# A change to a kernel

A Trainium2 kernel in raw Bass. Each change is traced through the code before it is run; then its result is given, and at the end why.

## The inputs

From the reference program:

~~~python
D_MODEL = 1024
BATCH = 1
SEQ = 1024
DEPTH = 1
MEM_LEN = 256
EPS = 1e-6
SB_HEADS = 16
SB_HEAD_DIM = 64
SB_WIDTH = SB_HEADS * SB_HEAD_DIM
SB_BLOCK = 128
SSD_EXPAND = 2
SSD_INNER = SSD_EXPAND * D_MODEL
SSD_HEAD_DIM = 64
SSD_HEADS = SSD_INNER // SSD_HEAD_DIM
SSD_GROUPS = 4
SSD_HEADS_PER_GROUP = SSD_HEADS // SSD_GROUPS
SSD_STATE = 128
SSD_CONV = 4
SSD_CHUNK = 128
SSD_CONV_DIM = SSD_INNER + 2 * SSD_GROUPS * SSD_STATE
MEM_HEADS = 4
MEM_HEAD_DIM = 256
MEM_WIDTH = MEM_HEADS * MEM_HEAD_DIM
N_BRANCHES = 3
D_FF = 4 * D_MODEL
IN_SIZES = (3 * SB_WIDTH, SSD_INNER, SSD_CONV_DIM, SSD_HEADS, MEM_WIDTH, N_BRANCHES * D_MODEL)
D_IN_PROJ = int(sum(IN_SIZES))
SPLIT_POINTS = tuple(int(v) for v in np.cumsum(IN_SIZES)[:-1])
kernel_name = "hybrid_gated_stickbreak_ssd_memxattn_block"
_drawn_inputs = setup_inputs
def setup_inputs(seed: int = 0) -> dict:
    key = jax.random.key(seed)
    ks = jax.random.split(key, 24)
    nrm = jax.random.normal
    f32 = jnp.float32
    def gain(k, n):
        return 1.0 + 0.05 * nrm(k, (DEPTH, n), f32)
    dt0 = jnp.exp(jax.random.uniform(ks[6], (DEPTH, SSD_HEADS), f32, minval=np.log(1e-3), maxval=np.log(1e-1)))
    dt_bias = dt0 + jnp.log(-jnp.expm1(-dt0))
    return {
        "x": nrm(ks[0], (BATCH, SEQ, D_MODEL), f32),
        "mem": nrm(ks[1], (BATCH, MEM_LEN, D_MODEL), f32),
        "norm_mix_pre": gain(ks[2], D_MODEL),
        "w_in": nrm(ks[3], (DEPTH, D_MODEL, D_IN_PROJ), f32) * D_MODEL ** -0.5,
        "conv_w": nrm(ks[4], (DEPTH, SSD_CONV, SSD_CONV_DIM), f32) * SSD_CONV ** -0.5,
        "conv_b": 0.02 * nrm(ks[5], (DEPTH, SSD_CONV_DIM), f32),
        "dt_bias": dt_bias,
        "a_log": jnp.log(jax.random.uniform(ks[7], (DEPTH, SSD_HEADS), f32, minval=1.0, maxval=16.0)),
        "d_skip": 1.0 + 0.1 * nrm(ks[8], (DEPTH, SSD_HEADS), f32),
        "ssd_norm": gain(ks[9], SSD_INNER),
        "norm_mem": gain(ks[10], D_MODEL),
        "w_mem_kv": nrm(ks[11], (DEPTH, D_MODEL, 2 * MEM_WIDTH), f32) * D_MODEL ** -0.5,
        "w_sb_out": nrm(ks[12], (DEPTH, SB_WIDTH, D_MODEL), f32) * SB_WIDTH ** -0.5,
        "w_ssd_out": nrm(ks[13], (DEPTH, SSD_INNER, D_MODEL), f32) * SSD_INNER ** -0.5,
        "w_mem_out": nrm(ks[14], (DEPTH, MEM_WIDTH, D_MODEL), f32) * MEM_WIDTH ** -0.5,
        "w_o": nrm(ks[15], (DEPTH, D_MODEL, D_MODEL), f32) * D_MODEL ** -0.5,
        "norm_mix_post": gain(ks[16], D_MODEL),
        "norm_mlp_pre": gain(ks[17], D_MODEL),
        "w_up": nrm(ks[18], (DEPTH, D_MODEL, D_FF), f32) * D_MODEL ** -0.5,
        "w_down": nrm(ks[19], (DEPTH, D_FF, D_MODEL), f32) * D_FF ** -0.5,
        "norm_mlp_post": gain(ks[20], D_MODEL),
    }
def setup_inputs(seed=0):
    import zlib
    import numpy as np
    out = dict(_drawn_inputs(seed))
    spreads = {}
    factors = {'conv_b': 16.615, 'norm_mem': 8.0, 'd_skip': 7.632, 'ssd_norm': 8.0}
    for name, (base, spread) in spreads.items():
        noise = np.random.default_rng([zlib.crc32(name.encode()), seed]).standard_normal(out[name].shape)
        drawn = base * np.exp(spread * noise) if base else spread * noise
        out[name] = __import__('jax').numpy.asarray(drawn.astype(out[name].dtype))
    for name, factor in factors.items():
        out[name] = (out[name] * factor).astype(out[name].dtype)
    return out
~~~

## The kernel

This version passes the check below. Parts that the changes do not touch are left out, as marked.

~~~python
from contextlib import ExitStack, contextmanager
from dataclasses import dataclass
from typing import Any
import concourse.bass as bass
from concourse import mybir
F32 = mybir.dt.float32
F32R = mybir.dt.float32r
ALU = mybir.AluOpType
ACT = mybir.ActivationFunctionType
AX_X = mybir.AxisListType.X
P = 128
D = 1024
KB = D // P
S = 1024
TB = S // P
HALF = 512
M = 256
MB = M // P
# ... lines 19 to 21 left out
GB = 4
MEM_HEADS = 4
MEM_SCALE = 256.0 ** -0.5
CONV = 4
# ... lines 26 to 69 left out
def norm_to_feature_major(nc, name, src, tokens, gain, xh, xl, consts):
    n_pairs = tokens // P // 2
    with stage(nc) as ctx:
        def sb(n, shape, dt=F32):
            return ctx.enter_context(nc.sbuf_tensor(f"{name}_{n}", shape, dt))
        def sem(n):
            return nc.alloc_semaphore(f"{name}_{n}")
# ... lines 77 to 91 left out
        def _(sp):
# ... lines 93 to 98 left out
        def _(act):
# ... lines 100 to 115 left out
        def _(dve):
# ... lines 117 to 140 left out
        def _(pe):
# ... lines 142 to 149 left out
class Ring:
    def __init__(self, nc, name, consts, raw, hi, lo):
        self.ones = consts["one"]
        self.raw, self.hi, self.lo = raw, hi, lo
        s = [nc.alloc_semaphore(f"{name}_{n}{i}") for n in ("loaded", "hi", "split", "used")
# ... lines 155 to 159 left out
def round_weights(nc, pool, ring, i, s):
    pool.wait_ge(ring.loaded[s], i * 16 + 16)
    pool.wait_ge(ring.used[s], i)
    nc.gpsimd.tensor_tensor(ring.hi[:, s].rearrange("p k n -> p (k n)"), ring.raw[:, s],
                            ring.ones[:].broadcast_to([P, D]), ALU.mult).then_inc(ring.hi_done[s], 1)
# ... lines 165 to 180 left out
def front(nc, ctx, a, proj, qk, kv, decay, table, dt_out, kept, xh, xl, consts):
    def sem(n):
        return nc.alloc_semaphore(f"fr_{n}")
    TILES, N_KV, Q = TB + MB, 2 * KB, KB // 2
    RAW, SLOTS, BACK = 4, 2, 5
    S1, S2, S3, A22, S4 = range(BACK)
    FIRST_COLS, LAST_COLS = slice(0, HALF), slice(HALF, S)
    LOWER, UPPER = slice(0, Q), slice(Q, KB)
    BLOCK_PAIRS = [(b, b + 1) for b in (*range(2, Z0 + Z_EARLY, 2), *range(MQ0, G0, 2))]
    PAIRS = len(BLOCK_PAIRS)
    N_SPLIT = sum(b < V0 for b, _ in BLOCK_PAIRS)
    FIRST_PAIR_ITEM = 2 + N_KV
    PRODUCTS = (1, 5, 2, 6, 7, 4, 3)
    T_ITEMS = (2, 5, 8, 11)
    def layout(stack, view, dt):
        def sb(n, shape, dt):
            return stack.enter_context(nc.sbuf_tensor(f"fr_{view}{n}", shape, dt))
        return {"t2": sb("t2", [P, 2, Q, HALF], dt), "t3": sb("t3", [P, 2, Q, HALF], dt), "t4": sb("t4", [P, 2, Q, HALF], dt),
                "w": sb("w", [P, RAW, D], F32), "fh": sb("fh", [P, SLOTS, D], F32R), "fl": sb("fl", [P, SLOTS, D], F32R),
                "back": sb("back", [P, 2 * BACK, HALF], dt), "sums": sb("sums", [P, 2, S], dt),
                "tiles": sb("tiles", [P, 4, S], dt), "hi": sb("hi", [P, 2, S], dt), "p1": sb("p1", [P, 2, HALF], F32)}
# ... lines 202 to 204 left out
    def small(n, shape, dt=F32):
        return ctx.enter_context(nc.sbuf_tensor(f"fr_{n}", shape, dt))
# ... lines 207 to 225 left out
    stats, gains, warm = small("stats", [P, 3, TILES]), small("gains", [P, 2, KB]), small("warm", [P, 1])
# ... lines 227 to 231 left out
    kv_tile = small("kvout", [P, 2, M])
    acc = ctx.enter_context(nc.psum_tensor("fr_ps", [P, 8, HALF], F32))
    def two_banks(b):
        return acc[:, b:b + 2].rearrange("p a n -> p (a n)")
    turned = [two_banks(4), two_banks(6)]
    ps_dtT = [acc[0:32, 3], acc[0:32, 6]]
# ... lines 238 to 244 stand in the diff
    squared, rooted, inverted, normed = sem("squared"), sem("rooted"), sem("inverted"), sem("normed")
    turned_done, gained, u_hi, u_split = sem("turned"), sem("gained"), sem("uhi"), sem("usplit")
    gains_loaded = sem("gains")
    w_loaded = [sem(f"wld{s}") for s in range(RAW)]
    first_rounded, first_w_split, first_used = sem("firstw"), sem("firstws"), sem("firstused")
    first_hi, first_lo, first_stored = sem("firsthi"), sem("firstlo"), sem("firstst")
    kv_hi, kv_split, kv_used, kv_out = (sem(n) for n in ("kvhi", "kvsplit", "kvused", "kvout"))
# ... lines 252 to 263 left out
        sem(n) for n in ("p1copied", "c11", "u2", "u3", "u4", "c22", "c21", "c12"))
# ... lines 265 to 296 left out
    def sync(sp, early_loads):
        def load_tile(i):
            if i >= 4:
                sp.wait_ge(normed, i - 3)
            src = a["x"][columns(i), :] if i < TB else a["mem"][columns(i - TB), :]
            sp.dma_start(x_tile[:, i % 4], src).then_inc(x_loaded[i % 4], 16)
        def load_item(n):
# ... lines 304 to 312 left out
            if n < 2:
                src = a["w_in"][n]
            elif n < FIRST_PAIR_ITEM:
                src = a["w_mem_kv"][n - 2]
            else:
                src = a["w_in"][BLOCK_PAIRS[(n - FIRST_PAIR_ITEM) // 2][n % 2]]
            sp.dma_start(raw_of(n), src).then_inc(w_loaded[n % RAW], 16)
        def store_kv(m):
            sp.wait_ge(kv_out, m + 1)
            sp.dma_start(kv[m], kv_tile[:, m % 2]).then_inc(kv_stored[m % 2], 16)
        def store_first():
            for b in range(2):
                sp.wait_ge(first_hi, b + 1)
                sp.dma_start(qk[0, b], hi_tiles[:, b].bitcast(F32)).then_inc(first_stored, 16)
                sp.wait_ge(first_lo, b + 1)
# ... lines 328 to 352 left out
        for dst, src in ((gains[:, 0], a["norm_mix_pre"]), (gains[:, 1], a["norm_mem"])):
# ... lines 354 to 361 left out
        for dst, src in ((wd, a["w_dt"]), (bias_row, a["dt_bias"].broadcast_to([P, 32])),
                         (a_row, a["a_log"].broadcast_to([P, 32]))):
# ... lines 364 to 389 left out
    def gpsimd(pool):
# ... lines 391 to 402 left out
        def weight_sums(c):
# ... lines 404 to 410 left out
            nc.gpsimd.tensor_tensor(sums[0], quarter_of(c, 1, 0), quarter_of(c, 1, 1), ALU.add).then_inc(summed_up, 1)
# ... lines 412 to 431 left out
        pool.wait_ge(u_split, TILES)
        nc.gpsimd.tensor_tensor(T2_raw, T3_raw, B11_raw, ALU.add).then_inc(t_far, 1)
# ... lines 434 to 437 left out
    def tensor(pe):
# ... lines 439 to 446 left out
        def piece(b, cols):
            half = cols.start // HALF
            out = acc[:, 2 * b + half, cols.start - half * HALF:cols.stop - half * HALF]
            for k in range(KB):
                for j, (l, r) in enumerate(split3((fh, xh), (fl, xl))):
                    last = nc.tensor.matmul(out, l[:, b, k * P:(k + 1) * P], r[:, k, cols],
                                            start=(k == 0 and j == 0), stop=(k == KB - 1 and j == 2))
            return last
        def pair_of(i):
# ... lines 456 to 466 stand in the diff
            for k in range(Q):
                for j, (l, r) in enumerate(split3(*zip(factor, moving))):
                    done = nc.tensor.matmul(bank(p, c), l[:, k * P:(k + 1) * P], r[:, k],
# ... lines 470 to 486 left out
                pe.wait_ge(t_split, 1)
            product(5, c, back_factor(S1), B12)
        def p2(c):
            if c:
                pe.wait_ge(c22_made, c)
                pe.wait_ge(u4_made, c)
            product(2, c, front_factor(c, 1), B21)
        def p6(c):
            pe.wait_ge(back_split[S2], c + 1)
            if c:
                pe.wait_ge(c11_made, c)
            else:
                pe.wait_ge(t_split, 2)
            product(6, c, back_factor(S2), T2)
        def p7(c):
            pe.wait_ge(back_split[S3], c + 1)
            if c:
                pe.wait_ge(u2_made, c)
            else:
                pe.wait_ge(t_split, 3)
                pe.wait_ge(kv_out, N_KV)
            product(7, c, back_factor(S3), T3)
        def p4(c):
            pe.wait_ge(back_split[A22], c + 1)
            if c:
                pe.wait_ge(u3_made, c)
            else:
# ... lines 514 to 522 left out
        def decays(h):
            for k in range(KB):
                for j, (l, r) in enumerate(split3((wdh, xh), (wdl, xl))):
# ... lines 526 to 530 left out
        for i in range(TB // 2):
            for n in range(2):
# ... lines 533 to 541 left out
                if 2 * i + n + 3 < TILES:
# ... lines 543 to 546 left out
        pe.wait_ge(gained, TILES)
        decays(1)
        pe.wait_ge(u_split, TILES)
        for m in range(N_KV):
            product_of_memory(m)
            if m == 3:
                pe.wait_ge(dtT_out, 2)
                pe.wait_ge(first_lo, 2)
# ... lines 555 to 577 left out
    def scalar(act):
# ... lines 579 to 592 left out
        def hi_of_first(b):
            act.wait_ge(first_used, b + 1)
            if b == 0:
                act.wait_ge(u_split, TILES)
                act.wait_ge(t_near, TB)
            nc.scalar.activation(hi_tiles[:, b], two_banks(2 * b), ACT.Copy).then_inc(first_hi, 1)
        def round_kv(m):
            n = m + 2
            act.wait_ge(w_loaded[n % RAW], loads_of(n))
            if m == 0:
                act.wait_ge(normed, TILES)
# ... lines 604 to 606 left out
                act.wait_ge(kv_used, m - 2)
            nc.scalar.activation(kv_slot(m)[0], raw_of(n), ACT.Copy).then_inc(kv_hi, 1)
        def evacuate_kv(m):
# ... lines 610 to 616 stand in the diff
                act.wait_ge(b12_stored, 32)
                act.wait_ge(dtT_done, 2)
            if n == 2:
# ... lines 620 to 625 left out
            out, src = {1: (B12[0], T1_raw), 2: (T2[0], T2_raw), 3: (T3[0], T3_raw), 4: (T4[0], T4_raw)}[n]
            nc.scalar.activation(out, src, ACT.Copy).then_inc(t_hi, 1)
# ... lines 628 to 636 left out
        def round_back(which, c):
# ... lines 638 to 644 left out
            elif which in (A22, S4):
                act.wait_ge(kv_used, N_KV)
# ... lines 647 to 716 left out
    def vector(dve):
        def invert(i):
            dve.wait_ge(rooted, i + 1)
            nc.vector.reciprocal(stats[:, 2, i:i + 1], stats[:, 1, i:i + 1]).then_inc(inverted, 1)
            dve.wait_ge(inverted, i + 1)
            if i >= 2:
                dve.wait_ge(turned_done, i - 1)
            nc.vector.tensor_scalar(u[:, i % 2], x_tile[:, i % 4], stats[:, 2, i:i + 1], None,
                                    ALU.mult).then_inc(normed, 1)
        def scale_turned(i):
            dve.wait_ge(turned_done, i + 1)
            if i >= 2:
                dve.wait_ge(u_split, i - 1)
                dve.wait_ge(u_hi, i - 1)
                dve.wait_ge(raw_kept, 2 * min(i - 1, TB // 2))
            if TB // 2 <= i - 2 < TB:
                dve.wait_ge(t_near, 2 * (i - 1 - TB // 2))
            which = 0 if i < TB else 1
            nc.vector.tensor_tensor(by_block(scaled[:, i % 2]), by_block(turned[i % 2]),
                                    gains[:, which][:, :, None].broadcast_to([P, KB, P]), ALU.mult).then_inc(gained, 1)
        def rest_of_u(i):
            dve.wait_ge(u_hi, i + 1)
            hi, lo = halves_of(i)
            nc.vector.tensor_tensor(lo, by_block(scaled[:, i % 2]), hi.bitcast(F32), ALU.subtract).then_inc(u_split, 1)
        def lo_of_first(b):
            dve.wait_ge(first_hi, b + 1)
            if b == 0:
                dve.wait_ge(turned_done, TILES)
            nc.vector.tensor_tensor(first_low[:, b], two_banks(2 * b), hi_tiles[:, b].bitcast(F32),
                                    ALU.subtract).then_inc(first_lo, 1)
# ... lines 747 to 755 left out
        def rest_of_t(n):
# ... lines 757 to 759 left out
            pair, src = {1: (B12, T1_raw), 2: (T2, T2_raw), 3: (T3, T3_raw), 4: (T4, T4_raw)}[n]
            nc.vector.tensor_tensor(pair[1], src, pair[0].bitcast(F32), ALU.subtract).then_inc(t_split, 1)
# ... lines 762 to 775 left out
        def c11(c):
# ... lines 777 to 779 left out
            if c == 0:
                dve.wait_ge(kv_used, N_KV)
            nc.vector.tensor_tensor(quarter_out(c, 0, FIRST_COLS), bank(2, c), p1_kept[:, c % 2], ALU.add).then_inc(c11_made, 1)
        def make_u2(c):
            dve.wait_ge(p_done[6], c + 1)
            nc.vector.tensor_tensor(quarter_out(c, 0, LAST_COLS), bank(6, c), p1_kept[:, c % 2], ALU.add).then_inc(u2_made, 1)
        def make_u3(c):
# ... lines 787 to 789 left out
            nc.vector.tensor_tensor(quarter_out(c, 1, FIRST_COLS), bank(7, c), quarter_out(c, 0, LAST_COLS),
                                    ALU.add).then_inc(u3_made, 1)
        def make_u4(c):
            dve.wait_ge(u3_made, c + 1)
            x = quarter_out(c, 0, LAST_COLS)
            nc.vector.tensor_tensor(x, bank(5, c), x, ALU.add).then_inc(u4_made, 1)
        def c22(c):
            nc.vector.tensor_tensor(quarter_out(c, 1, LAST_COLS), bank(5, c), quarter_out(c, 1, FIRST_COLS),
                                    ALU.add).then_inc(c22_made, 1)
# ... lines 799 to 803 left out
        def c12(c):
# ... lines 805 to 807 left out
            nc.vector.tensor_tensor(x, bank(3, c), x, ALU.add).then_inc(c12_made, 1)
        def lo_of_tile(c, row):
            dve.wait_ge(tile_hi, 2 * c + row + 1)
            x = 2 * (c % 2) + row
# ... lines 812 to 830 stand in the diff
        rest_of_kv(0)
        rest_of_kv(1)
        rest_of_kv(2)
# ... lines 834 to 836 left out
        for m in range(N_KV):
            if m + 3 < N_KV:
# ... lines 839 to 841 left out
            if m == 5:
                dve.wait_ge(small_loaded, 48)
                dve.wait_ge(dt_done, 1)
                nc.vector.tensor_tensor(dt_raw[:], ps_dt, bias_row[:, None, :].broadcast_to([P, TB, 32]),
                                        ALU.add).then_inc(dt_dve, 1)
                dve.wait_ge(dt_dve, 1)
                nc.vector.tensor_scalar(capped[:], dt_raw[:], 40.0, None, ALU.min).then_inc(dt_dve, 1)
            if m == 7:
                dve.wait_ge(dt_act, 3)
                nc.vector.tensor_tensor(dt_out[:], soft[:], dt_raw[:], ALU.max).then_inc(dt_dve, 1)
                nc.vector.tensor_scalar(a_row[:], a_row[:], -1.0, None, ALU.mult).then_inc(dt_dve, 1)
                dve.wait_ge(dt_dve, 4)
                nc.vector.tensor_tensor(da_out[:], dt_out[:], a_row[:, None, :].broadcast_to([P, TB, 32]),
                                        ALU.mult).then_inc(dt_dve, 1)
# ... lines 856 to 895 left out
    def load_kept(sp):
        sp.wait_ge(p_done[5], PAIRS)
        for part, x in enumerate(B12):
# ... lines 899 to 915 left out
def stick_breaking(nc, ctx, before, w_in, conv_w, conv_b, proj, qk, y, uh, ul, consts):
    def sb(n, shape, dt=F32):
        return ctx.enter_context(nc.sbuf_tensor(f"sb_{n}", shape, dt))
    def sem(n):
# ... lines 920 to 929 stand in the diff
    ident_r, hidden_r = sb("identr", [P, P], F32R), sb("hiddenr", [P, P], F32R)
    n_conv = MQ0 - X0
    cw, cb = sb("cw", [P, n_conv, CONV]), sb("cb", [P, n_conv])
    ps_z = ctx.enter_context(nc.psum_tensor("sb_psz", [P, S], F32))
# ... lines 934 to 937 left out
    scores, beta_done, keep_done, scanned, weighted = (
        sem(n) for n in ("scores", "beta", "keep", "scanned", "weighted"))
# ... lines 940 to 943 left out
    ps_g = ctx.enter_context(nc.psum_tensor("sb_psg", [P, 2, HALF], F32))
    small_loaded, zeroed = sem("small"), sem("zeroed")
    half_done = sem("halfdone")
    drained = [sem(f"drained{h}") for h in range(2)]
# ... lines 948 to 958 stand in the diff
    AT_STEP = (8, 10, 12, 14, 16, 18, 20, 22)
    fill_from = [0]
    for i in range(N):
        fill_from.append(fill_from[-1] + AT_STEP[i % TB])
    event_of = [i for i in range(N) for _ in range(AT_STEP[i % TB])]
    units, at_event, upto = [], [], []
    for i in range(EVENTS):
        here = []
        if i < N and i % STEPS in (V_AT, V_AT + 1):
            here += [("v", i // STEPS, 4 * (i % STEPS - V_AT), 4)]
        n = i - LAG
# ... lines 970 to 975 left out
    def kind_of(m):
        return kinds[m % PER]
    def begins(m):
        return event_of[m * 2 * PASSES]
    def ends(m, h):
        return event_of[m * 2 * PASSES + h * PASSES + PASSES - 1]
    def gates_before(m):
# ... lines 983 to 988 stand in the diff
    def row_of(m):
        return X0 + convs_before(m) if kind_of(m) == "x" else Z0 + Z_EARLY + gates_before(m)
    def load_q(sp, p, a):
        rows = slice(64 * a, 64 * a + 64)
        for half in range(2):
            to = slice(64 * half, 64 * half + 64)
            sp.dma_start(q_both[to, a].bitcast(F32), qk[half, p + Q0, rows]).then_inc(qk_loaded[a], 16)
    def load_k(sp, p, a):
        rows = slice(64 * a, 64 * a + 64)
        for half in range(2):
            to = slice(64 * half, 64 * half + 64)
            for part in range(2):
                sp.dma_start(k_twice[a][to, part].bitcast(F32), qk[part, p + K0, rows]).then_inc(qk_loaded[a], 16)
    def load_v(sp, p):
        signal, count = before.stored_at(V0 + p)
        sp.wait_ge(signal, count)
        sp.dma_start(v_raw[:], proj[V0 + p]).then_inc(v_loaded, 16)
    def load(sp, m):
# ... lines 1007 to 1009 left out
        sp.dma_start(ring.raw[:, s], w_in[row_of(m)]).then_inc(ring.loaded[s], 16)
    def early_loads(sp):
# ... lines 1012 to 1015 left out
        for dst, src in ((cw, conv_w), (cb, conv_b)):
            sp.dma_start(dst[:], src).then_inc(small_loaded, 16)
# ... lines 1018 to 1028 left out
    def sync(sp):
        def store(m):
            if kind_of(m) == "x":
                sp.wait_ge(silu_done, convs_before(m) + 1)
# ... lines 1033 to 1045 stand in the diff
                if at == V_AT + 2:
                    sp.wait_ge(turned, at_event[p * STEPS + V_AT + 1][0] + 1)
                    load_v(sp, p + 1)
                if at == TB:
# ... lines 1050 to 1053 left out
                sp.wait_ge(scores, p * STEPS)
                load_q(sp, p, 1)
                load_k(sp, p, 1)
            if at == Y_LAG + 1 and p >= 1:
# ... lines 1058 to 1065 stand in the diff
    def tensor(pe):
        def turn(u):
            kind, n, j0, cnt = units[u]
            if kind == "v" and u == at_event[n * STEPS + V_AT][0]:
# ... lines 1070 to 1074 left out
                pe.wait_ge(lo_done, u - 1)
            for j in range(j0, j0 + cnt):
                if kind == "v":
# ... lines 1078 to 1084 stand in the diff
            for x in range(first, min(end, FILL * 2 * PASSES)):
                m, h, k, j = x // (2 * PASSES), x // PASSES % 2, x % PASSES // 3, x % 3
                s = m % 2
# ... lines 1088 to 1098 left out
                last = nc.tensor.matmul(ps_g[:, h], l[:, s, k], r[:, k, h * HALF:(h + 1) * HALF],
# ... lines 1100 to 1102 left out
        def score(i):
# ... lines 1104 to 1113 left out
            first = S - cols
            for c in range(0, cols, HALF):
                e = min(cols, c + HALF)
                for part in range(2):
                    if c == 0 and part:
                        nc.tensor.matmul(ps_z[:, 0:P], ident_r[:], hidden_r[:], start=False, stop=False)
                    last = nc.tensor.matmul(ps_z[:, c:e], q_both[:, a, t * P:(t + 1) * P],
# ... lines 1121 to 1123 left out
        def weigh_values(n):
            G, a, t = n // 4, n // TB % 2, n % TB
            pe.wait_ge(lo_done, upto[n + LAG])
# ... lines 1127 to 1130 left out
            for j in range(t + 1):
                lo_col = max(0, j - (t - 3)) * P
                at = TB - 1 - j
                for part, w in enumerate((wth, wtl)):
                    last = nc.tensor.matmul(ps_y[:, lo_col:], v_both[:, a, at].rearrange("p h d -> p (h d)"),
# ... lines 1136 to 1138 left out
        for i in range(EVENTS):
# ... lines 1140 to 1145 left out
            if i >= Y_LAG and (i - Y_LAG) % 4 == 3:
                weigh_values(i - Y_LAG)
            if 0 < i < N:
                project(fill_from[i], middle)
            if LAG <= i < N + LAG:
                pe.wait_ge(weighted, i - LAG + 1)
# ... lines 1152 to 1155 left out
    def moved(u, dst, part):
        kind, n, j0, cnt = units[u]
        if kind == "v":
            ps = ps_t[:, u % 2, 0:cnt * P].rearrange("p (j a d) -> p a j d", j=cnt, a=2)
            return v_both[:, :, j0:j0 + cnt, part], ps
# ... lines 1161 to 1163 left out
    def scalar(act):
        def hi(u):
            kind, n, j0, _ = units[u]
            act.wait_ge(turned, u + 1)
            if kind == "v" and n and u == at_event[n * STEPS + V_AT][0]:
                act.wait_ge(y_done, n * 4)
            if kind == "w" and n >= 4 and n % 4 == 0 and j0 == TB - 1 - n % TB:
                act.wait_ge(y_done, n // 4)
            if kind == "w" and n == 0:
                for signal, count in before.outs:
                    act.wait_ge(signal, count)
            out, src = moved(u, wth, 0)
            nc.scalar.activation(out, src, ACT.Copy).then_inc(hi_done, 1)
        def evacuate(m, h):
            s, cols, kind = m % 2, slice(h * HALF, (h + 1) * HALF), kind_of(m)
            if h:
# ... lines 1180 to 1200 stand in the diff
                cols = (i % TB + 1) * P
                act.wait_ge(scores, i + 1)
                if i >= 3:
# ... lines 1204 to 1217 stand in the diff
                    if ends(m, h) == i:
                        evacuate(m, h)
            if i >= Y_LAG and (i - Y_LAG) % 4 == 3:
                G = (i - Y_LAG) // 4
# ... lines 1222 to 1226 left out
                nc.scalar.activation(y_tile[rows, (g % 2) * HALF:(g % 2 + 1) * HALF], ps_y[64:128],
                                     ACT.Copy).then_inc(y_upper, 1)
    def gpsimd(pool):
        def round_block(m):
# ... lines 1231 to 1237 left out
            nc.gpsimd.tensor_tensor(ring.hi[:, s].rearrange("p k n -> p (k n)"), ring.raw[:, s],
                                    ring.ones[:].broadcast_to([P, D]), ALU.mult).then_inc(ring.hi_done[s], 1)
# ... lines 1240 to 1248 left out
        for i in range(N):
            cols = (i % TB + 1) * P
            for m in range(1, FILL):
                if i == max(0, begins(m) - 2):
                    round_block(m)
                if i == max(0, begins(m) - 2) + 1:
# ... lines 1255 to 1261 stand in the diff
            dve.wait_ge(hi_done, u + 1)
# ... lines 1263 to 1290 stand in the diff
            rows = slice(64 * (g // 2), 64 * (g // 2) + 64)
            dve.wait_ge(y_done, G + 1)
            dve.wait_ge(y_upper, G + 1)
            half = y_tile[rows, (g % 2) * HALF:(g % 2 + 1) * HALF]
            nc.vector.tensor_tensor(half, ps_y[0:64], half, ALU.add).then_inc(y_out, 1)
# ... lines 1296 to 1300 left out
        nc.vector.memset(rest[:, :, 0:1], 1.0).then_inc(ones_set, 1)
        nc.vector.memset(padded[:, :, 0:CONV - 1], 0.0).then_inc(zeroed, 1)
        dve.wait_ge(ones_set, 1)
        dve.wait_ge(small_loaded, 32)
        for i in range(EVENTS):
            if i < N:
                cols = (i % TB + 1) * P
                dve.wait_ge(keep_done, i + 1)
                kept = rest[:, i % 3, 1:cols + 1]
                nc.vector.tensor_tensor_scan(kept, kept, kept, 1.0, ALU.mult, ALU.bypass).then_inc(scanned, 1)
            for u in at_event[i]:
# ... lines 1312 to 1322 stand in the diff
                        silu_of_gate(m, h)
            if i >= Y_LAG and (i - Y_LAG) % 4 == 3:
                add_halves((i - Y_LAG) // 4)
    return Programs(sync, gpsimd, tensor, scalar, vector), early_loads
def ssd(nc, w_in, w_out, proj, y, squares, decay, table, dt, d_rows, uh, ul, plain_ul, ps_first, consts):
    with stage(nc) as ctx:
        def sb(n, shape, dt_=F32):
            return ctx.enter_context(nc.sbuf_tensor(f"ssd_{n}", shape, dt_))
        def ps(n, shape):
            return ctx.enter_context(nc.psum_tensor(f"ssd_{n}", shape, F32))
        def sem(n):
            return nc.alloc_semaphore(f"ssd_{n}")
        R = HPG
        N = GROUPS * TB
        ring = Ring(nc, "sg", consts, sb("gw", [P, 2, D]), sb("gwh", [P, 2, KB, P], F32R), sb("gwl", [P, 2, KB, P], F32R))
        out_tile = sb("out", [P, 2, S])
# ... lines 1339 to 1350 left out
        part_sq, sum_sq, cb = sb("psq", [P, 2, P]), sb("ssq", [P, 2, P]), sb("cb", [P, P])
        tables, drow = sb("tables", [P, 3, TB, SSD_HEADS]), sb("drow", [P, GROUPS * GB])
        ps_g = ps_first[:, 0].rearrange("p (h n) -> p h n", h=2)
# ... lines 1354 to 1361 left out
        shifted, decayed, cb_done = (sem(n) for n in ("shifted", "decayed", "cb"))
# ... lines 1363 to 1371 left out
        g_stored = [sem(f"gstored{s}") for s in range(2)]
# ... lines 1373 to 1379 left out
        def ends(m, h):
            return (m * 2 * PASSES + h * PASSES + PASSES - 1) // SLOT
# ... lines 1382 to 1395 left out
        def _(sp):
            def load_bc(n):
                g, c = n // TB, n % TB
                for i, b in enumerate((B0, C0)):
                    sp.dma_start(bcT[:, n % 2, i], proj[b + g][:, c * P:(c + 1) * P]).then_inc(bc_loaded[n % 2], 16)
            def load_x(n):
                g, c = n // TB, n % TB
                src = proj[X0 + g * GB:X0 + (g + 1) * GB].rearrange("k p n -> p k n")[:, :, c * P:(c + 1) * P]
                sp.dma_start(xT[:, n % 2], src).then_inc(x_loaded[n % 2], 16)
            def load_z(n):
                g, c = n // TB, n % TB
                src = proj[Z0 + g * GB:Z0 + (g + 1) * GB].rearrange("k p n -> p k n")[:, :, c * P:(c + 1) * P]
                if n >= 2:
                    sp.wait_ge(y_done, n - 1)
                sp.dma_start(zT[:, n % 2], src).then_inc(z_loaded[n % 2], 16)
            def load_a(n):
                src = decay[0, n:n + 1].broadcast_to([P, R, P])
                sp.dma_start(a_row[:, n % 2], src).then_inc(a_loaded[n % 2], 16)
            def load_e(n):
                for half in range(2):
                    src = decay[1, n:n + 1].rearrange("a (q h) l -> a q h l", h=2)[:, :, half]
# ... lines 1417 to 1499 left out
        def _(pe):
# ... lines 1501 to 1594 left out
        def _(act):
# ... lines 1596 to 1690 left out
        def _(pool):
# ... lines 1692 to 1751 left out
        def _(dve):
# ... lines 1753 to 1833 left out
def merge_branches(nc, ctx, w_out, proj, kv, y, squares, ssd_gain, merged, yh, yl, plain_yl, ps, first_wh, first_wl, consts):
# ... lines 1835 to 1838 left out
    DB = 2
    UNITS, STEPS, PERIOD, MA0 = 2 * MEM_HEADS, 4, 5, 5
    STAT_AT = (7, 9, 20, 24)
    def sb(n, shape, dt=F32):
        return ctx.enter_context(nc.sbuf_tensor(f"mg_{n}", shape, dt))
    def sem(n):
        return nc.alloc_semaphore(f"mg_{n}")
    def ps_(n, shape):
        return ctx.enter_context(nc.psum_tensor(f"mg_{n}", shape, F32))
# ... lines 1848 to 1855 left out
    y_tile = sb("y", [P, HALF])
# ... lines 1857 to 1867 left out
    multiplied, summed = sem("mult"), sem("summed")
    gain_loaded, ssq_loaded, g_summed, g_rooted, g_inverted = (
        sem(n) for n in ("gain", "ssqld", "gsum", "groot", "ginv"))
    q_loaded, q_hi, q_split, k_loaded, k_hi, k_split = (
        sem(n) for n in ("qld", "qhi", "qsplit", "kld", "khi", "ksplit"))
    v_loaded, v_turned, v_hi, v_split = (sem(n) for n in ("vld", "vturned", "vhi", "vsplit"))
    scores, topped, lessened, e_done, inverted, prob_done = (
        sem(n) for n in ("scores", "topped", "less", "e", "inverted", "prob"))
# ... lines 1876 to 1900 left out
    def sync(sp, early):
# ... lines 1902 to 1923 left out
        def load_q(u):
            h, half = u // 2, u % 2
            if u:
                sp.wait_ge(q_split, u)
            src = proj[MQ0 + h * DB:MQ0 + (h + 1) * DB].rearrange("k p n -> p k n")[:, :, half * HALF:(half + 1) * HALF]
# ... lines 1929 to 1937 left out
        def store_memory(u, d):
            h, half = u // 2, u % 2
# ... lines 1940 to 1976 left out
    def gpsimd(pool):
# ... lines 1978 to 1987 left out
        def add(n):
# ... lines 1989 to 2282 left out
def mix_and_mlp(nc, ctx, merge, merged, w_o, x, mix_gain, mlp_gain, w_up, w_down, closing_gain, h, f_kept, dst, consts):
    def sem(n):
        return nc.alloc_semaphore(f"ff_{n}")
    T_SLOTS, RAW = 3, 3
    N_UP, PAIRS, Q = FF_CHUNKS * KB, FF_CHUNKS * KB // 2, KB // 2
# ... lines 2288 to 2299 left out
    def layout(stack, view, dt):
        def sb(n, shape, dt):
            return stack.enter_context(nc.sbuf_tensor(f"ff_{view}{n}", shape, dt))
# ... lines 2303 to 2306 left out
        sb("end", [P, 32], F32)
# ... lines 2308 to 2338 left out
    acc = ctx.enter_context(nc.psum_tensor("ff_ps", [P, 4, D], F32))
# ... lines 2340 to 2365 left out
        sem(n) for n in ("mixed", "msummed", "mrooted", "minverted", "mscaled", "hadded", "hst"))
# ... lines 2367 to 2370 left out
        sem(n) for n in ("t1made", "t1hi", "t1split", "t2made", "t2hi", "t2split"))
# ... lines 2372 to 2377 left out
        sem(n) for n in ("p1copied", "u2", "u3", "u4", "c22", "c21", "c12"))
# ... lines 2379 to 2382 left out
        sem(n) for n in ("dnhi", "dnsplit", "fhi", "fsplit", "blockused", "partdone"))
# ... lines 2384 to 2387 left out
        sem(n) for n in ("summed", "rooted", "inverted", "scaled", "finished", "lastadded", "stored"))
# ... lines 2389 to 2404 left out
    def chain(c):
        half = c // KB
# ... lines 2407 to 2510 left out
        for dst_, src in ((gain, mix_gain), (gains[:], mlp_gain)):
# ... lines 2512 to 3027 left out
    def vector(dve):
# ... lines 3029 to 3047 left out
        def scale_turned(t):
            dve.wait_ge(turned_done, t + 1)
            if t and t < TB - 1:
                dve.wait_ge(v_split, t)
            if 0 < t <= TB // 2:
                dve.wait_ge(b11_kept, t)
                dve.wait_ge(b21_kept, t)
            if TB // 2 < t < TB - 1:
                dve.wait_ge(t2_made, t - TB // 2)
                dve.wait_ge(t3_made, t - TB // 2)
            nc.vector.tensor_tensor(v_of(t), by_block(turned),
                                    gains[:, :, None].broadcast_to([P, KB, P]), ALU.mult).then_inc(gained, 1)
# ... lines 3060 to 3209 left out
        def invert(t):
            dve.wait_ge(rooted, t + 1)
            nc.vector.reciprocal(stats[:, 2, t:t + 1], stats[:, 1, t:t + 1]).then_inc(inverted, 1)
            dve.wait_ge(inverted, t + 1)
# ... lines 3214 to 3338 left out
def set_constants(nc, consts):
    with stage(nc) as ctx:
# ... lines 3341 to 3343 left out
        def _(pool):
# ... lines 3345 to 3354 left out
def layer(nc, a, out, scratch):
    proj, qk, y, kv, h = (scratch[n] for n in ("proj", "qk", "y", "kv", "h"))
    decay, table, squares = scratch["decay"], scratch["table"], scratch["squares"]
    with ExitStack() as ctx:
        def sb(c, n, shape, dt=F32):
            return c.enter_context(nc.sbuf_tensor(n, shape, dt))
# ... lines 3361 to 3368 left out
        with ExitStack() as c:
            xh, xl = sb(c, "uh", [P, KB, S], F32R), sb(c, "ul", [P, KB, S], F32R)
            with stage(nc) as begin:
# ... lines 3372 to 3377 left out
                def _(sp):
# ... lines 3379 to 3381 left out
                def _(pool):
# ... lines 3383 to 3385 left out
                def _(pe):
# ... lines 3387 to 3389 left out
                def _(act):
# ... lines 3391 to 3393 left out
                def _(dve):
                    first.vector(dve)
                    stick.vector(dve)
            ps_first = c.enter_context(nc.psum_tensor("first_ps", [P, 2, S], F32))
            first_weights = ssd(nc, a["w_in"], a["w_branch"], proj, y, squares, decay, table, dt, a["d_skip"], xh, xl,
                                plain_ul, ps_first, consts)
        with stage(nc) as rest:
            with ExitStack() as c:
# ... lines 3402 to 3404 left out
                c.enter_context(nc.psum_tensor("kept_ps", [P, 2, S], F32))
# ... lines 3406 to 3411 left out
            def _(sp):
# ... lines 3413 to 3415 left out
            def _(pool):
# ... lines 3417 to 3419 left out
            def _(pe):
# ... lines 3421 to 3423 left out
            def _(act):
# ... lines 3425 to 3427 left out
            def _(dve):
# ... lines 3429 to 3456 left out
def kernel(**inputs):
# ... lines 3458 to 3465 left out
    scratch = {n: nc.dram_tensor(f"scratch_{n}", shape, F32, kind=KIND).ap()
# ... lines 3467 to 3472 left out
~~~

## The check

Each version is built for the chip and then run in the instruction-level simulator with its race detector on. The run must end, and the outputs must be finite and agree with the reference within bounds. A version can fail by a data race, a semaphore race, a deadlock, NaN or inf, wrong values, a read of memory that it has not written, or a refusal by the build. The simulator fills memory that was never written with NaN and refuses most reads of bytes that still belong to an earlier tile.

## Change 1, to the kernel above

~~~diff
--- before.py
+++ after.py
@@ -238,7 +238,7 @@
     ps_dt = acc[:, 0, 0:TB * 32].rearrange("p (t c) -> p t c", t=TB)
     ps_cs = acc[:, 1].rearrange("p (a n) -> p a n", a=2)
     ps_csT = acc[0:32, 6:8].rearrange("p a n -> p (a n)")
-    ps_kv = [acc[:, b, 0:M] for b in (4, 5)]
+    ps_kv = [acc[:, b, half * M:(half + 1) * M] for half in range(2) for b in (4, 5)]
     def bank(p, c):
         return acc[:, (len(PRODUCTS) * c + PRODUCTS.index(p)) % 8]
     x_loaded = [sem(f"xld{s}") for s in range(4)]
@@ -456,11 +456,11 @@
             return slice(i * 2 * P, (i + 1) * 2 * P)
         def product_of_memory(m):
             pe.wait_ge(kv_split, m + 1)
-            if m >= 2:
-                pe.wait_ge(kv_out, m - 1)
+            if m >= len(ps_kv):
+                pe.wait_ge(kv_out, m - len(ps_kv) + 1)
             for k in range(KB):
                 for j, (l, r) in enumerate(split3((kv_slot(m)[0], memh), (kv_slot(m)[1], meml))):
-                    last = nc.tensor.matmul(ps_kv[m % 2], l[:, k * P:(k + 1) * P], r[:, k],
+                    last = nc.tensor.matmul(ps_kv[m % len(ps_kv)], l[:, k * P:(k + 1) * P], r[:, k],
                                             start=(k == 0 and j == 0), stop=(k == KB - 1 and j == 2))
             last.then_inc(kv_used, 1)
         def product(p, c, factor, moving):
@@ -610,7 +610,7 @@
             act.wait_ge(kv_used, m + 1)
             if m >= 2:
                 act.wait_ge(kv_stored[m % 2], 16 * (m // 2))
-            nc.scalar.activation(kv_tile[:, m % 2], ps_kv[m % 2], ACT.Copy).then_inc(kv_out, 1)
+            nc.scalar.activation(kv_tile[:, m % 2], ps_kv[m % len(ps_kv)], ACT.Copy).then_inc(kv_out, 1)
         def round_t(n):
             if n == 1:
                 act.wait_ge(t_near, TB)
@@ -812,19 +812,20 @@
             nc.vector.tensor_tensor(tiles_low[:, x], tiles[:, x], hi_tiles[:, row].bitcast(F32),
                                     ALU.subtract).then_inc(tile_lo, 1)
         dve.wait_ge(gains_loaded, 32)
+        for i in range(3):
+            invert(i)
+            if i:
+                scale_turned(i - 1)
         for i in range(2):
-            invert(i)
-        scale_turned(0)
-        for i in range(1, TILES):
-            if i == 1:
-                rest_of_u(0)
-                scale_turned(1)
-                rest_of_u(1)
-                invert(2)
-            else:
-                scale_turned(i)
-                if i + 1 < TILES:
-                    invert(i + 1)
+            rest_of_u(i)
+        invert(3)
+        for i in range(2, TILES):
+            scale_turned(i)
+            if i == 2:
+                rest_of_u(i)
+            if i + 2 < TILES:
+                invert(i + 2)
+            if i > 2:
                 rest_of_u(i)
             if i == TB - 3:
                 take_decays(0)
@@ -920,10 +921,11 @@
         return nc.alloc_semaphore(f"sb_{n}")
     KV_BLOCKS = 2 * KB
     w_lo, wtl = sb("wl", [P, 2, KB, P], F32R), sb("wtl", [P, TB, HALF], F32R)
-    v_both, out_tile = sb("v", [P, 2, TB, 2, 64], F32R), sb("out", [P, 2, S])
+    v_both = sb("v", [P, 2, TB, 2, 64], F32R)
+    y_tile, _ = sb("y", [P, S]), sb("gap", [P, S])
     v_raw, sigm = sb("vraw", [P, S]), sb("sigm", [P, S])
     q_both, k_twice = sb("q", [P, 2, S], F32R), [sb(f"k{a}", [P, 2, S], F32R) for a in range(2)]
-    y_tile, beta, _ = sb("y", [P, S]), sb("beta", [P, 3, S]), sb("gap", [P, 3, S])
+    beta, out_tile = sb("beta", [P, 4, S]), sb("out", [P, 3, S])
     w_hi, wth, w_raw = sb("wh", [P, 2, KB, P], F32R), sb("wth", [P, TB, HALF], F32R), sb("w", [P, 2, D])
     ring = Ring(nc, "sb", consts, w_raw, w_hi, w_lo)
     rest, padded = sb("rest", [P, 3, S + 1]), sb("padded", [P, 2, CONV - 1 + S])
@@ -948,11 +950,11 @@
     z_sigm = [sem(f"zsigm{h}") for h in range(2)]
     multiplied = [sem(f"multiplied{h}") for h in range(2)]
     conv_step, sigm_done, silu_done = sem("convstep"), sem("sigm"), sem("silu")
-    g_stored = [sem(f"gstored{s}") for s in range(2)]
+    g_stored = [sem(f"gstored{s}") for s in range(3)]
     STEPS = 2 * TB
     N = SB_PAIRS * STEPS
-    LAG, Y_LAG = 2, 3
-    V_AT = 4
+    LAG, Y_LAG = 3, 4
+    V_AT = 5
     EVENTS = N + Y_LAG
     FILL = SB_PAIRS * PER
     PASSES = KB * 3
@@ -983,6 +985,10 @@
         return sum(kind_of(x) == "z" for x in range(m))
     def convs_before(m):
         return m - gates_before(m)
+    def tile_at(m):
+        return 2 if kind_of(m) == "z" else convs_before(m) % 2
+    def uses_before(m):
+        return gates_before(m) if kind_of(m) == "z" else convs_before(m) // 2
     def freed(h, m):
         by_dve = gates_before(m)
         return (drained[h], m - by_dve), (multiplied[h], by_dve)
@@ -1033,13 +1039,13 @@
             else:
                 sp.wait_ge(multiplied[0], gates_before(m) + 1)
                 sp.wait_ge(multiplied[1], gates_before(m) + 1)
-            sp.dma_start(proj[row_of(m)], out_tile[:, m % 2]).then_inc(g_stored[m % 2], 16)
+            sp.dma_start(proj[row_of(m)], out_tile[:, tile_at(m)]).then_inc(g_stored[tile_at(m)], 16)
         for i in range(EVENTS + 4):
             for m in range(2, FILL):
                 if i == max(0, begins(m) - 5):
                     load(sp, m)
             for m in range(FILL):
-                if i == ends(m, 1) + {"x": 5, "z": 2}[kind_of(m)]:
+                if i == ends(m, 1) + {"x": 6, "z": 2}[kind_of(m)]:
                     store(m)
             p, at = i // STEPS, i % STEPS
             if p + 1 < SB_PAIRS:
@@ -1058,8 +1064,9 @@
                 sp.wait_ge(y_out, p * 4)
                 sp.dma_start(y[Y_SB + p - 1], y_tile[:]).then_inc(stored, 16)
         sp.wait_ge(stored, 16 * SB_PAIRS)
+        for s, n in enumerate((convs_before(FILL) // 2, convs_before(FILL) // 2, gates_before(FILL))):
+            sp.wait_ge(g_stored[s], 16 * n)
         for s in range(2):
-            sp.wait_ge(g_stored[s], 16 * FILL // 2)
             sp.wait_ge(before.kv_stored[s], 16 * KV_BLOCKS // 2)
         for signal, count in before.outs:
             sp.wait_ge(signal, count)
@@ -1078,7 +1085,7 @@
                     src = v_raw[:, j * P:(j + 1) * P]
                 else:
                     c = j - (TB - 1 - n % TB)
-                    src = beta[:, n % 3, c * P:(c + 1) * P]
+                    src = beta[:, n % 4, c * P:(c + 1) * P]
                 last = nc.tensor.transpose(ps_t[:, u % 2, (j - j0) * P:(j - j0 + 1) * P], src, consts["ident"][:])
             last.then_inc(turned, 1)
         def project(first, end):
@@ -1180,21 +1187,21 @@
                 act.wait_ge(ring.used[s], m // 2 + 1)
             else:
                 act.wait_ge(half_done, m + 1)
-                if kind == "z" and m >= 2:
-                    act.wait_ge(g_stored[s], (m // 2) * 16)
+                if kind == "z" and uses_before(m):
+                    act.wait_ge(g_stored[2], uses_before(m) * 16)
                 if kind == "x" and convs_before(m) >= 2:
                     act.wait_ge(conv_step, (convs_before(m) - 1) * CONV)
             if kind == "x":
                 nc.scalar.activation(padded[:, convs_before(m) % 2, CONV - 1 + h * HALF:CONV - 1 + (h + 1) * HALF],
                                      ps_g[:, h], ACT.Copy).then_inc(drained[h], 1)
             else:
-                nc.scalar.activation(out_tile[:, s, cols], ps_g[:, h], ACT.Sigmoid).then_inc(z_sigm[h], 1)
+                nc.scalar.activation(out_tile[:, 2, cols], ps_g[:, h], ACT.Sigmoid).then_inc(z_sigm[h], 1)
         def sigmoid_of_conv(m):
             n = convs_before(m)
             act.wait_ge(conv_step, (n + 1) * CONV)
             if n:
                 act.wait_ge(silu_done, n)
-            nc.scalar.activation(sigm[:], out_tile[:, m % 2], ACT.Sigmoid).then_inc(sigm_done, 1)
+            nc.scalar.activation(sigm[:], out_tile[:, tile_at(m)], ACT.Sigmoid).then_inc(sigm_done, 1)
         act.wait_ge(zeroed, 1)
         for i in range(EVENTS):
             if i < N:
@@ -1204,14 +1211,14 @@
                     act.wait_ge(weighted, i - 2)
                 nc.scalar.activation(rest[:, i % 3, 1:cols + 1], ps_z[:, 0:cols], ACT.Sigmoid,
                                      scale=-0.125).then_inc(keep_done, 1)
-                if i >= 3:
+                if i >= 4:
                     act.wait_ge(turned, upto[i - 1])
-                nc.scalar.activation(beta[:, i % 3, 0:cols], ps_z[:, 0:cols], ACT.Sigmoid,
+                nc.scalar.activation(beta[:, i % 4, 0:cols], ps_z[:, 0:cols], ACT.Sigmoid,
                                      scale=0.125).then_inc(beta_done, 1)
             for u in at_event[i]:
                 hi(u)
             for m in range(FILL):
-                if kind_of(m) == "x" and i == ends(m, 1) + 3:
+                if kind_of(m) == "x" and i == min(ends(m, 1) + 4, EVENTS - 1):
                     sigmoid_of_conv(m)
             for m in range(FILL):
                 for h in range(2):
@@ -1255,7 +1262,7 @@
                     rest_of_block(m)
             pool.wait_ge(scanned, i + 1)
             pool.wait_ge(beta_done, i + 1)
-            nc.gpsimd.tensor_tensor(beta[:, i % 3, 0:cols], beta[:, i % 3, 0:cols], rest[:, i % 3, 0:cols],
+            nc.gpsimd.tensor_tensor(beta[:, i % 4, 0:cols], beta[:, i % 4, 0:cols], rest[:, i % 3, 0:cols],
                                     ALU.mult).then_inc(weighted, 1)
     def vector(dve):
         def lo(u):
@@ -1263,28 +1270,27 @@
             out, src = moved(u, wtl, 1)
             hi = moved(u, wth, 0)[0].bitcast(F32)
             nc.vector.tensor_tensor(out, src, hi, ALU.subtract).then_inc(lo_done, 1)
-        def convolve(m, taps):
-            n, s = convs_before(m), m % 2
-            for tap in taps:
-                if tap == 0:
-                    for h in range(2):
-                        dve.wait_ge(drained[h], n + 1)
-                    if m >= 2:
-                        dve.wait_ge(g_stored[s], (m // 2) * 16)
-                    nc.vector.tensor_scalar(out_tile[:, s], padded[:, n % 2, 0:S], cw[:, n, 0:1], cb[:, n:n + 1],
-                                            ALU.mult, ALU.add).then_inc(conv_step, 1)
-                else:
-                    dve.wait_ge(conv_step, n * CONV + tap)
-                    nc.vector.scalar_tensor_tensor(
-                        out_tile[:, s], padded[:, n % 2, tap:tap + S], cw[:, n, tap:tap + 1],
-                        out_tile[:, s], ALU.mult, ALU.add).then_inc(conv_step, 1)
+        def convolve(m, tap):
+            n, s = convs_before(m), tile_at(m)
+            if tap == 0:
+                for h in range(2):
+                    dve.wait_ge(drained[h], n + 1)
+                if uses_before(m):
+                    dve.wait_ge(g_stored[s], uses_before(m) * 16)
+                nc.vector.tensor_scalar(out_tile[:, s], padded[:, n % 2, 0:S], cw[:, n, 0:1], cb[:, n:n + 1],
+                                        ALU.mult, ALU.add).then_inc(conv_step, 1)
+            else:
+                dve.wait_ge(conv_step, n * CONV + tap)
+                nc.vector.scalar_tensor_tensor(
+                    out_tile[:, s], padded[:, n % 2, tap:tap + S], cw[:, n, tap:tap + 1],
+                    out_tile[:, s], ALU.mult, ALU.add).then_inc(conv_step, 1)
         def silu(m):
             dve.wait_ge(sigm_done, convs_before(m) + 1)
-            nc.vector.tensor_tensor(out_tile[:, m % 2], out_tile[:, m % 2], sigm[:], ALU.mult).then_inc(silu_done, 1)
+            nc.vector.tensor_tensor(out_tile[:, tile_at(m)], out_tile[:, tile_at(m)], sigm[:], ALU.mult).then_inc(silu_done, 1)
         def silu_of_gate(m, h):
             cols = slice(h * HALF, (h + 1) * HALF)
             dve.wait_ge(z_sigm[h], gates_before(m) + 1)
-            nc.vector.tensor_tensor(out_tile[:, m % 2, cols], ps_g[:, h], out_tile[:, m % 2, cols],
+            nc.vector.tensor_tensor(out_tile[:, 2, cols], ps_g[:, h], out_tile[:, 2, cols],
                                     ALU.mult).then_inc(multiplied[h], 1)
         def add_halves(G):
             g = G % 4
@@ -1312,11 +1318,10 @@
                 lo(u)
             for m in range(FILL):
                 end = ends(m, 1)
-                if kind_of(m) == "x" and i == end + 1:
-                    convolve(m, range(2))
-                if kind_of(m) == "x" and i == end + 2:
-                    convolve(m, range(2, CONV))
-                if kind_of(m) == "x" and i == end + 4:
+                for tap in range(0, CONV):
+                    if kind_of(m) == "x" and i == min(end + max(tap, 1), EVENTS - 1):
+                        convolve(m, tap)
+                if kind_of(m) == "x" and i == min(end + 5, EVENTS - 1):
                     silu(m)
                 for h in range(2):
                     if kind_of(m) == "z" and i == ends(m, h):
~~~

### Trace

1. Hunks in order.
   - `ps_kv` goes from 2 entries (banks 4 and 5, columns 0:256) to 4. Index 0 is bank 4 low, 1 is bank 5 low, 2 is bank 4 high, 3 is bank 5 high.
   - `product_of_memory` waits on `kv_out` only from m = 4; `evacuate_kv` indexes modulo 4.
   - The order of `invert`, `scale_turned` and `rest_of_u` changes in the front.
   - SBUF order changes: `y_tile` and a one-S gap replace `out`; `beta` gets 4 slots and `out_tile` 3.
   - `g_stored` has 3 semaphores; LAG is 3, Y_LAG 4, V_AT 5; `tile_at` and `uses_before` are new.
   - Stores, final waits, the transpose source, sigmoids, the multiply and the convolution steps follow these.

2. Memory products, first trips. m=0 writes bank 4 low after `kv_split` 1, and `last.then_inc(kv_used, 1)` makes 1. m=1 writes bank 5 low. m=2 writes bank 4 high after `kv_split` 3. The old code also took `pe.wait_ge(kv_out, m - 1)`, so `kv_out` 1 had to come first; the new `if m >= len(ps_kv)` skips it.

3. What reads bank 4 then? `evacuate_kv(0)` waits `kv_used` 1 and reads `ps_kv[0]` on ScalarE. Can `kv_split` 3 order it before product 2? VectorE issues `rest_of_kv(0)`, `(1)`, `(2)` before its m loop, so the third split needs only the third rounding. `round_kv(2)` does not need any memory product, so nothing visible on that chain passes through evacuation 0. The order of calls on ScalarE is left out.

4. Bytes do not overlap: columns 0:256 are read while 256:512 are written. The bank does. The Trainium skill's PSUM page says a TensorE write and a ScalarE read on one bank and quadrant collide even at disjoint columns, and that the guard must be by bank. Both use all 128 partitions, so all four quadrants are shared. The accumulate bits are harmless: group 0 has stopped before m=2 starts with `start=`.

5. Middle trip: m=6 writes bank 4 high and waits `kv_out` 3, so evacuation 2 is done. Evacuation 4 reads bank 4 low and waits for `kv_used` 5; no printed line puts it before product 6. Last trip: m=15 writes bank 5 high after `kv_out` 12, while evacuation 13 reads bank 5 low. `kv_split` 16 follows `round_kv(15)`, whose wait is `kv_used` 13, so this also leaves evacuation 13 open. The former code required `kv_out` 14 here. The bank pairing is exposed on nearly every trip.

6. After the products, `p7(0)` uses index 4, bank 4, and has `pe.wait_ge(kv_out, N_KV)`; that closes the exit. On entry `pe.wait_ge(gained, TILES)` closes reads of `turned` in banks 4 to 7.

7. Front order. The prologue is invert 0, invert 1, scale 0, invert 2, scale 1, rest 0, rest 1, invert 3. Invert 2 waits `turned_done` 1, already met by scale 0. Scale 2 waits `u_split` 1, issued. In the loop, scale i meets `turned_done` i+1, which is exactly what invert(i+2) waits. At i=3, scale 3 wants `u_split` 2, from rest 1. At i=9 no invert remains. `scaled` slot 1 at i=3 is protected by `u_split`, `u_hi` and `raw_kept`. `rooted` comes from left-out ScalarE code, so its side is not judged.

8. Does four-slot `beta` stay consistent? Item i uses i%4; item i-4 is transposed at event i-4+3 = i-1. `act.wait_ge(turned, upto[i - 1])` from i = 4 covers it. Pool writes `beta[:, i % 4]` and reads `rest[:, i % 3]`; ScalarE rewrites `rest` after `weighted` i-2. At i=4, slot 0 waits for event 3's units. Closed.

9. Values and weights. `v` for pair n turns at events 16n+5 and 16n+6; the previous pair's last weighing is at (16n-1)+4 = 16n+3, and `hi` waits `y_done` 4n. The first weighing of pair n is at 16n+3+4 = 16n+7, after the turns. `load_v` runs at 16n+7 and waits on the event 16n+6 unit. The order holds. `wth` reuse at n=4 waits `y_done` 1; group 0 is weighed at event 7, the same event, and PE calls `weigh_values` earlier in the event body.

10. Output tiles. Convs alternate slots 0 and 1; `uses_before` is convs // 2, matching the stores earlier into that slot. Gates use slot 2 and count all prior gates. A conv at end e runs taps at e+1, e+1, e+2, e+3, sigmoid e+4, silu e+5, store e+6; each stage after the first tap waits `conv_step`, `sigm_done`, or `silu_done`. With end at most N-1, silu would reach N+4 and is clamped to EVENTS-1 = N+3, while SP's loop extends to N+7, so the last store is reached.

11. Could the single gate tile deadlock? Gate m's store is on SP at e+2 and waits only both `multiplied` counts. A following gate half ends at least 24 passes later, at least e+1, and ScalarE waits `g_stored[2]`. SP's printed waits up to e+2 need earlier events only. No cycle is visible. The final counts require an even number of convs; `kinds` is left out.

12. Space: old out 2S + y 1S + beta 3S + gap 3S = 9S; new y 1S + gap 1S + beta 4S + out 3S = 9S, or 36,864 bytes per partition either way. `out_tile` now lies where the 3S gap was. What the front keeps there is in left-out lines, so nothing rests on that.

13. Ranking. The rewritten event schedule closes in the printed lines. The `kv_out` wait has been thinned as though PSUM were guarded by columns, while two pairs of buffers share banks 4 and 5. PE writes at m=2 are left unordered against ScalarE's read of bank 4 from m=0. The doubt is whether the left-out ScalarE order or the detector's granularity hides it. The forecast is a PSUM bank conflict, reported as a data race.

Verdict before the run: it fails with a data race (chance of passing: 40 in 100).

### Result

The version failed with a data race.

~~~text
PsumBankConflict: PSUM bank conflict (core 0): PE WRITE(fr_ps) and the earlier Activation READ(fr_ps) both use PSUM bank 4, partitions 0-31, and nothing orders them: the earlier instruction is Activation instruction #47 and engine PE is only synchronized with Activation instructions through #44.
Prior Instruction I-8099 : ACT Activation wait:S[fr_kvused]>=1 out=[dt.float32@fr_kvout_set:[[512, 128], [1, 256]]] in=[dt.float32@fr_ps_set+2048:[[4096, 128], [1, 256]], 0, 1, 0] func=ActivationFunctionType.Copy  update:S[fr_kvout]++1
Current Instruction I-1949 :  PE Matmult wait:S[fr_kvsplit]>=3 out=[dt.float32@fr_ps_set+2304:[[4096, 128], [1, 256]]] in=[dt.float32r@fr_tiles_set:[[4096, 128], [1, 256]], dt.float32r@fr_fh_set+1024:[[2048, 128], [1, 128]]] start_tensor_calc=True stop_tensor_calc=False tile_size=(128, 128) tile_position=(0, 0) 
~~~

## Trying a fix

Steps 3 to 5 found this fault: I-1949, the PE product m=2 with only `kv_split` 3 behind it, writes bank 4 at byte 2304, while I-8099, evacuation 0 after `kv_used` 1, reads byte 2048. The wait must follow the two banks, not the four halves.

~~~diff
--- before.py
+++ after.py
@@ -457,6 +457,6 @@
         def product_of_memory(m):
             pe.wait_ge(kv_split, m + 1)
-            if m >= len(ps_kv):
-                pe.wait_ge(kv_out, m - len(ps_kv) + 1)
+            if m >= 2:
+                pe.wait_ge(kv_out, m - 1)
             for k in range(KB):
                 for j, (l, r) in enumerate(split3((kv_slot(m)[0], memh), (kv_slot(m)[1], meml))):
~~~

Product m and evacuation m-2 use the same bank, and `kv_out` m-1 now counts exactly that evacuation; evacuation m-1 reads the other bank. The four halves and the other parts of the change stay. The wait needs only earlier products, so no cycle is added. The remaining risk is a fault hidden so far: `out_tile` over the former gap, or the longer lags meeting left-out waits. Chance of passing: 74 in 100.

The patched version passed the check.

The run confirms that `kv_out` m-1 from m = 2 cures the conflict; it was not run on a chip. The four halves remain but give no extra run-ahead, so that part of the change is given up; one accumulator per bank in `ps_kv` was the other place. "byte 2304" and "byte 2048" are false: they are fp32 element offsets. "needs only earlier products" is false too: `evacuate_kv` also waits `kv_stored` from its third call. That no cycle arises also rests on ScalarE's order of calls, which is left out; the run ended, so none did.

## Why change 1 failed

The deciding rule is the message's and the Trainium skill's PSUM page's: two engines are kept apart by bank and quadrant, and disjoint columns do not help. Before the change, `ps_kv` held one accumulator per bank, and each product from the third on waited for the last evacuation of its own bank.

A chip is harmed too when the two accesses overlap: the page gives status 1004 and wrong read data. How often they would overlap was not run.

The trace in hindsight. Steps 2 to 4 decided it, and they hold. The message confirms the pair of accesses, and that evacuation 0 stands beyond the point that PE had synchronized with, which step 3 had left open. Step 5's arithmetic holds, but its "exposed on nearly every trip" rests on the left-out ScalarE order; trips after m = 2 were not reached in the failing run. Step 7 set aside the `rooted` side and step 11 the parity of convs; the patched version keeps those hunks and passed, so the simulator accepts them. No second fault showed.

To carry over. When a change splits a PSUM accumulator into column halves of one bank to gain buffers, list for each matmul the reader of the other half on the same quadrants and require a wait that orders them, since disjoint columns do not prevent a collision.
